# A change to a kernel

A Trainium2 kernel in Tile. Each change is traced through the code before it is run; then its result is given, and at the end why.

## The inputs

From the reference program:

~~~python
D_MODEL = 1024
BATCH = 1
SEQ = 512
DEPTH = 2
N_A_LAYERS = DEPTH // 2
N_B_LAYERS = DEPTH - N_A_LAYERS
CONV_WIDTH = 31
HEAD_DIM = 64
N_HEADS = D_MODEL // HEAD_DIM
N_KV_HEADS = N_HEADS // 4
GROUP = N_HEADS // N_KV_HEADS
WINDOW = 128
BLOCK = 128
N_BUCKETS = 32
MAX_DISTANCE = 128
D_FF = -(-8 * D_MODEL // (3 * 256)) * 256
EPS = 1e-6
NEG_INF = -1e30
kernel_name = "yoco_conformer_swa_sink_hybrid"
_drawn_inputs = setup_inputs
def setup_inputs(seed: int = 0) -> dict:
    key = jax.random.key(seed)
    ks = jax.random.split(key, 24)
    f32 = jnp.float32
    D, HD, KVD = D_MODEL, N_HEADS * HEAD_DIM, N_KV_HEADS * HEAD_DIM
    nrm = lambda k, shape, scale: jax.random.normal(k, shape, f32) * scale
    gain = lambda k, shape: 1.0 + 0.05 * jax.random.normal(k, shape, f32)
    return {
        "x": jax.random.normal(ks[0], (BATCH, SEQ, D), f32),
        "norm_mix": gain(ks[1], (DEPTH, D)),
        "norm_ffn": gain(ks[2], (DEPTH, D)),
        "conv_w_pw1": nrm(ks[3], (N_A_LAYERS, D, 2 * D), D ** -0.5),
        "conv_b_pw1": nrm(ks[4], (N_A_LAYERS, 2 * D), 0.02),
        "conv_w_dw": nrm(ks[5], (N_A_LAYERS, CONV_WIDTH, D), CONV_WIDTH ** -0.5),
        "conv_b_dw": nrm(ks[6], (N_A_LAYERS, D), 0.02),
        "conv_ln_g": gain(ks[7], (N_A_LAYERS, D)),
        "conv_ln_b": nrm(ks[8], (N_A_LAYERS, D), 0.02),
        "conv_w_pw2": nrm(ks[9], (N_A_LAYERS, D, D), D ** -0.5),
        "conv_b_pw2": nrm(ks[10], (N_A_LAYERS, D), 0.02),
        "norm_kv": gain(ks[11], (D,)),
        "w_kv": nrm(ks[12], (D, 2 * KVD), D ** -0.5),
        "w_q": nrm(ks[13], (N_B_LAYERS, D, HD), D ** -0.5),
        "w_o": nrm(ks[14], (N_B_LAYERS, HD, D), HD ** -0.5),
        "sinks": nrm(ks[15], (N_B_LAYERS, N_HEADS), 0.5),
        "rel_bias": nrm(ks[16], (N_BUCKETS, N_HEADS), 0.5),
        "ffn_w_up": nrm(ks[17], (DEPTH, D, 2 * D_FF), D ** -0.5),
        "ffn_w_down": nrm(ks[18], (DEPTH, D_FF, D), D_FF ** -0.5),
        "norm_final": gain(ks[19], (D,)),
    }
def setup_inputs(seed=0):
    import zlib
    import numpy as np
    out = dict(_drawn_inputs(seed))
    spreads = {}
    factors = {'conv_b_pw1': 3.659, 'conv_ln_b': 4.162, 'norm_kv': 4.739, 'sinks': 8.0}
    for name, (base, spread) in spreads.items():
        noise = np.random.default_rng([zlib.crc32(name.encode()), seed]).standard_normal(out[name].shape)
        drawn = base * np.exp(spread * noise) if base else spread * noise
        out[name] = __import__('jax').numpy.asarray(drawn.astype(out[name].dtype))
    for name, factor in factors.items():
        out[name] = (out[name] * factor).astype(out[name].dtype)
    return out
~~~

## The kernel

This version passes the check below. Parts that the changes do not touch are left out, as marked.

~~~python
from contextlib import ExitStack, nullcontext
import numpy as np
import concourse.bass as bass
import concourse.tile as tile
from concourse import mybir
from concourse.masks import make_identity
from concourse._compat import with_exitstack
F32 = mybir.dt.float32
F32R = mybir.dt.float32r
AF = mybir.ActivationFunctionType
ALU = mybir.AluOpType
PSUM = bass.MemoryType.PSUM
DRAM = bass.MemoryType.DRAM
P = 128
D = 1024
S = 512
FF = 2816
KT = D // P
FT = FF // P
TAPS = 31
PAD = TAPS - 1
NH = 16
HD = 64
NBLK = S // P
BAND = 2 * P
NBUCKET = 32
EPS = 1e-6
# ... lines 28 to 36 stand in the diff
ROUND_COLS = [4 * sum(ROUNDS[:ct]) for ct in range(KT + 1)]
Q_HEADS = [g * 8 + s * 4 + j for g in range(2) for j in range(4) for s in range(2)]
HEAD_COLS = np.concatenate([np.arange(h * HD, (h + 1) * HD) for h in Q_HEADS])
PARAM_COLS = {}
_c = 0
for _n, _k in (("mix0", 8), ("mix1", 8), ("ffn0", 8), ("ffn1", 8), ("b1", 16), ("bdw", 8),
               ("lng", 8), ("lnb", 8), ("b2", 8), ("kv", 8), ("fin", 8)):
    PARAM_COLS[_n] = _c
    _c += _k
NPARAM = _c
def chunk_plan():
    plan = []
    def pw1():
        plan.extend(("pw1", ct, half) for ct in range(KT) for half in range(2))
    def pw2():
        for g in range(2):
            for kp in range(KT // 2):
                plan.append(("pw2", kp, g))
    def ups(layer, lo, hi):
        for pair in range(lo, hi):
            if pair >= PLAIN[layer]:
                plan.extend(("prod", layer, pair, j) for j in range(7))
                continue
            for half in range(2):
                for which in range(2):
# ... lines 62 to 67 stand in the diff
    pw1()
    pw2()
    for part in HALVES0:
        ffn(0, *part)
    for part in range(2):
        for half in range(2):
            plan.append(("kv", part, half))
    for quarter in range(4):
        for half in range(2):
            plan.append(("q", half, quarter))
    for part in range(2):
        for g in range(2):
            for kp in range(2):
                plan.append(("o", part * 2 + kp, g))
    for part in HALVES1:
        ffn(1, *part)
    ups(1, *LAST)
    for kp in range(*LAST):
        for g in range(2):
# ... lines 87 to 98 stand in the diff
        if c[0] == "pw1":
            t = w["conv_w_pw1"][0].reshape(2, 4, P, 2, KT, P)[c[2], :, :, :, c[1]].reshape(4, P, 2 * P)
        elif c[0] in ("kv", "up", "q"):
            if c[0] == "q":
                src, half, col = q, c[1], c[2] * 256
            elif c[0] == "kv":
                src, half, col = w["w_kv"], c[2], c[1] * 256
# ... lines 106 to 118 stand in the diff
    t = np.empty((4, 32, ROUND_COLS[-1]), np.float32)
    for ct, r in enumerate(ROUNDS):
        j = TAPS - N_DIAG[ct] - 4 * r
        part = taps[j:j + 4 * r, ct].reshape(r, 4, 4, 32)
        t[:, :, ROUND_COLS[ct]:ROUND_COLS[ct + 1]] = part.transpose(1, 3, 2, 0).reshape(4, 32, 4 * r)
    return t.reshape(P, -1)
def lay_params(w):
    vecs = {
        "mix0": w["norm_mix"][0], "mix1": w["norm_mix"][1],
        "ffn0": w["norm_ffn"][0], "ffn1": w["norm_ffn"][1],
        "b1": w["conv_b_pw1"][0], "bdw": w["conv_b_dw"][0],
        "lng": w["conv_ln_g"][0], "lnb": w["conv_ln_b"][0],
        "b2": w["conv_b_pw2"][0], "kv": w["norm_kv"], "fin": w["norm_final"],
    }
    return np.concatenate([vecs[n].reshape(-1, P) for n in PARAM_COLS]).T.copy()
def band_onehot():
    dist = np.arange(128)
    half = NBUCKET // 2
    ratio = np.log(np.maximum(dist, 1).astype(np.float32) / half) / np.float32(np.log(128 / half))
    large = np.minimum(half + (ratio * (NBUCKET - half)).astype(np.int32), NBUCKET - 1)
    bucket = np.where(dist < half, dist, large)
    t = np.zeros((NBUCKET + 1, 3 * P), np.float32)
# ... lines 141 to 146 left out
def hybrid_trunk(ctx: ExitStack, tc: tile.TileContext, xT, W, prm_in, wdw_in, rnd_in, sinks, relb, onehot, fin, out):
    nc = tc.nc
    cpool = ctx.enter_context(tc.tile_pool(name="const", bufs=1))
    quads = ctx.enter_context(tc.tile_pool(name="quads", bufs=11))
    wpool = ctx.enter_context(tc.tile_pool(name="wts", bufs=4))
    tmp = ctx.enter_context(tc.tile_pool(name="tmp", bufs=5))
    small = ctx.enter_context(tc.tile_pool(name="small", bufs=4))
    ps = ctx.enter_context(tc.tile_pool(name="ps", bufs=8, space=PSUM))
    dpool = ctx.enter_context(tc.tile_pool(name="dram", bufs=1, space=DRAM))
    ctr = [0]
    def uid(s):
        ctr[0] += 1
        return f"{s}{ctr[0]}"
    def bank():
        return ps.tile([P, 512], F32, tag="bank", name=uid("bank"))
    def quad(dt=F32R):
        return quads.tile([P, 4, 512], dt, tag="quad", name=uid("quad"))
    def temp():
        return tmp.tile([P, 512], F32, tag="tmp", name=uid("tmp"))
    def f32(ap):
# ... lines 167 to 194 stand in the diff
            nc.vector.tensor_add(a12, a12, a11)
# ... lines 196 to 206 stand in the diff
                stream["dma"] += 1
                continue
            r = wpool.tile([P, 1024], F32, tag="raw", name=uid("raw"), bufs=4)
            nc.sync.dma_start(r, W[CHUNK_AT[PLAN[i]]])
            raws[i] = r
# ... lines 212 to 228 stand in the diff
            done = (nc.scalar.copy(hi, r).ins, lo_engine[0].tensor_sub(lo, r, f32(hi)).ins)
        splits[i] = (hi, lo)
        return done
    class Turn:
        last = None
        def __call__(self, op, *args, **kw):
            with tc.issue_after(self.last) if self.last is not None else nullcontext():
                self.last = op(*args, **kw).ins
    jobs, background, rate, seen = [], [], [0], [0]
    def job(gen, *points):
        jobs.append([gen, points, 0])
    def due_at(points, g):
        for (g0, n0), (g1, n1) in zip(points, points[1:]):
            if g <= g1:
                return n0 + (n1 - n0) * (g - g0) / (g1 - g0)
        return 1 << 30
    def pace():
        g = seen[0] = seen[0] + 1
# ... lines 247 to 252 left out
    def tick(n):
        while n > 0 and background:
            if next(background[0], "end") == "end":
                background.pop(0)
            else:
                n -= 1
    def flush():
        for j in jobs:
            for _ in j[0]:
                pass
        jobs.clear()
        tick(1 << 30)
    due = [0.0]
    def get(*key):
        advance()
        pace()
        due[0] += rate[0]
        tick(int(due[0]))
        due[0] -= int(due[0])
        i = stream["use"]
# ... lines 273 to 279 stand in the diff
    def in_turn(*args, **kw):
        with tc.issue_after(turn[0]) if turn[0] is not None else nullcontext():
            turn[0] = nc.tensor.matmul(*args, **kw).ins
    def mm3_in_turn(out, w, x, start, stop):
        in_turn(out, w[0], x[0], start=start, stop=False)
        in_turn(out, w[0], x[1], start=False, stop=False)
        in_turn(out, w[1], x[0], start=False, stop=stop)
    def mm3(out, w, x, start, stop, **kw):
        nc.tensor.matmul(out, w[0], x[0], start=start, stop=False, **kw)
        nc.tensor.matmul(out, w[0], x[1], start=False, stop=False, **kw)
        nc.tensor.matmul(out, w[1], x[0], start=False, stop=stop, **kw)
    class Act:
        def __init__(self, n):
            self.q = [tuple(quad() for _ in range(2)) for _ in range(-(-n // 4))]
        def __getitem__(self, i):
            a, b = self.q[i // 4]
            return a[:, i % 4, :], b[:, i % 4, :]
    HALF = (slice(0, 256), slice(256, 512))
    hT = cpool.tile([P, KT, S], F32, tag="h", name="h")
    h = [hT[:, i, :] for i in range(KT)]
    prm = cpool.tile([P, NPARAM], F32, tag="prm", name="prm")
    conv_stage = ExitStack()
    cv = conv_stage.enter_context(tc.tile_pool(name="conv", bufs=2))
    wdw = cv.tile([P, KT, TAPS], F32, tag="wdw", name="wdw", bufs=1)
# ... lines 304 to 308 left out
    for i in range(2):
        early.append(tuple(wpool.tile([P, 1024], dt, tag=tag, name=uid(tag), **kw) for dt, tag, kw in
                           ((F32, "raw", dict(bufs=4)), (F32R, "whi", {}), (F32R, "wlo", {}))))
    rnd = cv.tile([P, ROUND_COLS[-1]], F32, tag="rnd", name="rnd", bufs=1)
    nc.scalar.dma_start(early[0][0][:, 0:256], W[0][:, 0:256])
    nc.scalar.dma_start(rnd, rnd_in)
    def load_x(a, b):
        nc.sync.dma_start(hT[:, a:b, :], xT[a:b].rearrange("k p s -> p k s"))
    load_x(0, 1)
    load_x(1, 2)
    nc.sync.dma_start(early[0][0][:, 256:1024], W[0][:, 256:1024])
    load_x(2, 4)
    nc.sync.dma_start(early[1][0], W[1])
# ... lines 322 to 330 left out
    for _ in range(N_WARM):
# ... lines 332 to 343 left out
    class Rms:
        def __init__(self, bc, matmul=None):
            self.acc = {}
            self.bc = bc
            self.stage = 0
            self.matmul = matmul or nc.tensor.matmul
        def add(self, t, eng=nc.gpsimd, own=False):
            sq = temp()
            if own:
                eng.tensor_mul(sq, t, t)
            else:
                nc.scalar.square(sq, t)
            if eng in self.acc:
                eng.tensor_add(sq, self.acc[eng], sq)
            self.acc[eng] = sq
        def step1(self):
# ... lines 360 to 362 left out
            st = bank()
            parts = [(i, a) for a in self.acc.values() for i in range(NBLK)]
            for n, (i, a) in enumerate(parts):
                self.matmul(st[:, i:i + 1], a[:, i * P:(i + 1) * P], ones_c, start=n == 0, stop=n == len(parts) - 1)
            ms = small.tile([P, 4], F32, tag="ms", name=uid("ms"))
            self.had = nc.vector.tensor_scalar(ms, st[:, 0:4], 1.0 / D, EPS, op0=ALU.mult, op1=ALU.add).ins
            self.rs = small.tile([P, 4], F32, tag="rs", name=uid("rs"))
            nc.gpsimd.tensor_tensor(self.rs, ms, mhalf, op=ALU.pow)
        def step2(self):
            self.step1()
            if self.stage != 2:
                self.stage = 2
                nc.scalar.copy(self.bc, spread(self.rs, self.matmul))
            return self.bc
    def spread(cols, matmul):
        pb = bank()
        for n in range(NBLK):
            matmul(pb[:, n * P:(n + 1) * P], cols[:, n:n + 1].to_broadcast([P, P]), ident, start=n == 0,
                   stop=n == NBLK - 1, skip_group_check=True)
        return pb
    def new_bc():
        return tmp.tile([P, 512], F32, tag="rsbc", name=uid("rsbc"), bufs=1)
    def split_scaled(dst, src, g):
        nc.scalar.mul(dst[0], src, g)
        nc.vector.scalar_tensor_tensor(dst[1], src, g, f32(dst[0]), op0=ALU.mult, op1=ALU.subtract)
    def split(dst, src):
        nc.scalar.copy(dst[0], src)
        nc.vector.tensor_sub(dst[1], src, f32(dst[0]))
    def cut(pair, tok):
        return pair[0][:, tok], pair[1][:, tok]
    def down_group(keys, act_of):
        banks = [bank() for _ in range(4)]
        last = len(keys) - 1
        for ci, (key, kts) in enumerate(keys):
            whi, wlo = get(*key)
            order = [(k, m) for k in range(2) for m in range(4)]
            if ci == last:
                order = [(k, m) for m in range(4) for k in range(2)]
            for k, m in order:
                sl = slice(m * P, (m + 1) * P)
                mm3(banks[m], (whi[:, k, sl], wlo[:, k, sl]), act_of(kts + k), ci == 0 and k == 0, ci == last and k == 1)
# ... lines 404 to 409 stand in the diff
            for m in range(4):
                t = h[g * 4 + m]
# ... lines 412 to 417 stand in the diff
            rs_bc = rms.step2()
            for m in range(2):
                t1, t2 = temp(), temp()
                nc.vector.tensor_mul(t1, banks[m], rs_bc)
                nc.scalar.activation(t1, t1, AF.Silu)
                nc.vector.tensor_mul(t2, banks[2 + m], rs_bc)
                nc.gpsimd.tensor_mul(t2, t1, t2)
                split(hid[2 * (pair - lo) + m], t2)
        for pair in range(lo, hi):
            banks = [bank() for _ in range(4)]
            for half in range(2):
                for which in range(2):
                    whi, wlo = get("up", layer, pair, half, which)
                    order = [(k, m) for k in range(4) for m in range(2)]
                    if half == 1:
                        order = [(k, m) for m in range(2) for k in range(4)]
                    for k, m in order:
                        sl = slice(m * P, (m + 1) * P)
                        mm3(banks[which * 2 + m], (whi[:, k, sl], wlo[:, k, sl]), xg[half * 4 + k],
                            half == 0 and k == 0, half == 1 and k == 3)
                    if half == 0 and which == 1:
                        rms.step1()
            evac(pair, banks)
        return hid
    def right_factors(row, x):
        tiles = [str_pool[0].tile([P, 3, 1024], F32, tag="blocks", name=uid("blocks")) for _ in range(2)]
        b = [[t[:, n] for n in range(2)] for t in tiles]
        t3 = tiles[0][:, 2]
        def parts(j, src, sign=1):
            hi, lo = quad_of(j)
            if sign > 0:
                nc.scalar.copy(hi, src)
                nc.vector.tensor_sub(lo, src, f32(hi))
            else:
                nc.scalar.mul(hi, src, -1.0)
                nc.vector.scalar_tensor_tensor(lo, src, -1.0, f32(hi), op0=ALU.mult, op1=ALU.subtract)
        def quad_of(j):
            q = quads.tile([P, 2, 4, 256], F32R, tag="quad", name=uid("quad"))
            x[j] = q
            return tuple(q[:, n].rearrange("p k s -> p (k s)") for n in range(2))
        def rows(half):
            for k in range(4):
                i = half * 4 + k
                dst = tiles[half][:, 0:2].rearrange("p j (k s) -> p j k s", k=4)[:, :, k, :]
                row(i, dst)
                if k % 2:
                    yield
        (b11, b12), (b21, b22) = b
        yield from rows(0)
        parts(0, b11)
        yield
        yield from rows(1)
        parts(1, b21)
        yield
        nc.vector.tensor_sub(t3, b22, b12)
        nc.vector.tensor_sub(b12, b11, b12)
        yield
        nc.vector.tensor_add(b11, b22, b12)
        parts(2, b11, -1)
        yield
        parts(3, b12)
        yield
        parts(4, t3)
        yield
        parts(5, b22)
        yield
# ... lines 484 to 497 stand in the diff
            def product(j, dst, first, last):
                whi, wlo = get("prod", layer, pair, j)
                x = xs[j]
                for n, (k, m) in enumerate((k, m) for m in range(2) for k in range(4)):
                    sl = slice(m * P, (m + 1) * P)
                    mm3(dst[:, m * 256:(m + 1) * 256], (whi[:, k, sl], wlo[:, k, sl]), (x[:, 0, k, :], x[:, 1, k, :]),
                        first and n == 0, last and n == 7, skip_group_check=True)
            def copied(src):
                t = temp()
                nc.scalar.copy(t, src)
                return t
            product(0, a, True, False)
            nc.scalar.copy(g1, a)
            product(1, b, True, True)
            nc.vector.tensor_add(g1, b, g1)
            nc.scalar.activation(g1, g1, AF.Silu)
            product(2, a, False, False)
            nc.scalar.copy(g2, a)
            product(3, c, True, False)
            t3 = copied(c)
            product(4, a, False, False)
            nc.vector.tensor_add(t3, a, t3)
            product(5, c, False, True)
            nc.vector.tensor_add(g2, c, g2)
            nc.scalar.activation(g2, g2, AF.Silu)
# ... lines 523 to 528 stand in the diff
            self.gains = gains
            self.x, self.rms = None, None
        def on_h(self, i):
            g = self.gains[0]
            if self.x is None:
                self.x = {g: Act(KT)}
                self.rms = Rms(new_bc())
            split_scaled(self.x[g][i], h[i], col(g, i))
            self.rms.add(h[i])
        def later(self):
            for g in self.gains[1:]:
                self.x[g] = Act(KT)
# ... lines 541 to 543 left out
    def four_by(dt=F32):
        return [q[:, i, :] for q in (quad(dt), quad(dt)) for i in range(4)]
    with conv_stage:
        sk = cpool.tile([P, NH], F32, tag="sk", name="sk")
        fd = dpool.tile([16, NH, 3 * P], F32, tag="fd", name="fd")
        f1 = dpool.tile([1, NH * 3 * P], F32, tag="f1", name="f1")
        def table_in():
            nonlocal oh, lhs
            t = temp()
            oh, lhs = t[0:NBUCKET + 1, 0:3 * P], t[0:NBUCKET + 1, 3 * P:3 * P + NH]
            nc.sync.dma_start(sk, sinks.to_broadcast([P, NH]))
# ... lines 555 to 558 left out
        def table():
            pf = bank()
            fs = temp()[0:NH, 0:3 * P]
            nc.tensor.matmul(pf[0:NH, 0:3 * P], lhs, oh, start=True, stop=True)
            nc.scalar.mul(fs, pf[0:NH, 0:3 * P], -1.0)
            nc.scalar.mul(sk, sk, -1.0)
            nc.sync.dma_start(f1.rearrange("o (h k) -> (o h) k", h=NH), fs)
        def table_rows():
            nc.sync.dma_start(fd.rearrange("q h k -> q (h k)"), f1.to_broadcast([16, NH * 3 * P]))
        x = Act(KT)
        y = four_by()
        slots = four_by()
        accs = slots[4:]
        del slots[4:]
        extra = quad(F32)
# ... lines 574 to 577 left out
        tables = [quads.tile([P, 64, 32], F32, tag="quad", name=uid("tables")) for _ in range(2)]
# ... lines 579 to 591 left out
        def round_weights(cts, after=None):
# ... lines 593 to 598 left out
        for k in range(KT):
# ... lines 600 to 602 left out
            for i, a, b in {0: ((0, 0, 256),), 1: ((0, 256, 512),), 2: ((0, 512, 1024),),
                            4: ((1, 0, 256),), 5: ((1, 256, 512),), 6: ((1, 512, 1024),)}.get(k, ()):
                r, hi, lo = (t[:, a:b] for t in early[i])
# ... lines 606 to 622 left out
        held[0] = (acts.last, dves.last)
        split_limit[0] = 5
        copies = Turn()
        class Conv:
            def __init__(self, ct):
                self.ct, self.r, self.nd = ct, ROUNDS[ct], N_DVE[ct]
                self.n_diag = N_DIAG[ct]
                self.j0 = TAPS - self.n_diag - 4 * self.r
            def tap(self, j):
                return wdw[:, self.ct, j:j + 1]
            def project(self, inside):
                ct = self.ct
                self.lin, self.gt = bank(), bank()
                for half in range(2):
                    whi, wlo = get("pw1", ct, half)
                    order = [(k, w) for k in range(4) for w in (1, 0)]
                    if half:
                        order = [(k, w) for w in (1, 0) for k in range(4)] if ct else order
                    for n, (k, w) in enumerate(order):
                        sl = slice(w * P, (w + 1) * P)
# ... lines 643 to 654 left out
                self.gated = nc.vector.scalar_tensor_tensor(a[:, PAD:], self.lin, col("b1", ct), sig, op0=ALU.add,
                                                            op1=ALU.mult).ins
# ... lines 657 to 659 left out
                ad = dpool.tile([P, row], F32, tag=uid("rows"), name=uid("rowsd"))
# ... lines 661 to 672 left out
            def diagonals(self):
                self.c = [bank()[:, 0:S // 2] for _ in HALF]
                for half, tok in enumerate(HALF):
                    for n in range(self.n_diag):
                        j = TAPS - self.n_diag + n
                        in_turn(self.c[half], diag[:, n, :], self.a[:, j + tok.start:j + tok.stop], start=n == 0, stop=False,
                                skip_group_check=True)
            def rounds(self, half=None):
                if not self.n_diag:
                    self.c = bank()
                tok, c = (slice(0, S), self.c) if half is None else (HALF[half], self.c[half])
# ... lines 684 to 691 left out
            def products(self):
                ct, acc = self.ct, None
                for j in range(self.nd, self.j0):
                    pr = next_of(0, slots)
                    src = self.a[:, j:j + S]
# ... lines 697 to 705 left out
            def taps(self):
                ct, nd, c = self.ct, self.nd, bank()
                for i in range(nd):
                    src, to = self.a[:, i:i + S], y[ct] if i == nd - 1 else c
# ... lines 710 to 715 left out
            def last(self):
# ... lines 717 to 731 left out
        def sums(*cts):
            if st[0] is None:
                st[0] = bank()
            src = []
# ... lines 736 to 752 left out
        def last_sums(b, c, half):
            tok = HALF[half]
# ... lines 755 to 806 left out
        for ct, c in enumerate(convs):
# ... lines 808 to 812 left out
        for c in convs[KT - 4:KT - 1]:
            c.rounds()
            c.last()
        split_limit[0] = 1 << 30
        held[0] = (tapped.last, convs[KT - 2].joined)
# ... lines 818 to 823 left out
        for half in range(2):
            end.rounds(half)
            end.join(half)
            b = means() if b is None else b
            last_sums(b, end.c, half)
        pm, prs = scales(b)
        z = Act(KT)
        dve, act, ts = Turn(), Turn(), [temp() for _ in range(KT)]
        for i in range(KT):
            t, ln = ts[i], dict(scale=col("lng", i), bias=col("lnb", i))
# ... lines 834 to 838 left out
            else:
                act(nc.scalar.activation, t, t, AF.Silu, **ln)
                act(nc.scalar.copy, z[i][0], t)
            if i:
                dve(nc.vector.tensor_sub, z[i - 1][1], ts[i - 1], f32(z[i - 1][0]))
        dve(nc.vector.tensor_sub, z[KT - 1][1], ts[KT - 1], f32(z[KT - 1][0]))
    def pw2(z, nxt):
        for g in range(2):
            banks = down_group([(("pw2", kp, g), 2 * kp) for kp in range(KT // 2)], lambda kt: z[kt])
            for m in range(4):
                i = g * 4 + m
# ... lines 850 to 867 stand in the diff
        rs2 = n.rms.step2().rearrange("p (j s) -> p j s", j=2)
        def row(i, dst):
            nc.vector.scalar_tensor_tensor(dst, h[i].rearrange("p (j s) -> p j s", j=2), col(gain, i), rs2,
                                           op0=ALU.mult, op1=ALU.mult)
        yield from right_factors(row, x)
    def ffn_parts(layer, parts, n, on_h=None):
        gain = n.gains[0]
        right = {}
        background.append(factors(gain, n, right))
        rate[0] = 1.5
        ffn_part(layer, 0, n.x[gain], n.rms)
        flush()
        rate[0] = 0
        for part in range(1, parts):
            ffn_part(layer, part, right, None, on_h if part == parts - 1 else None)
        return right
    n0 = Next(("ffn0",))
    pw2(z, n0)
# ... lines 886 to 893 stand in the diff
        rate[0] = 2
        xkv = x["kv"]
        kq = quads.tile([P, 2, 2, 512], F32R, tag="quad", name="kq")
        vq = quads.tile([P, 4, 2, 2, HD], F32, tag="quad", name=uid("vq"))
        kb = [bank() for _ in range(2)]
        for half in range(2):
            whi, wlo = get("kv", 0, half)
            for k in range(4):
                for m in range(2):
                    sl = slice(m * P, (m + 1) * P)
                    mm3(kb[m], (whi[:, k, sl], wlo[:, k, sl]), xkv[half * 4 + k],
                        half == 0 and k == 0, half == 1 and k == 3)
        rms.step1()
        vb = [bank() for _ in range(4)]
        for half in range(2):
            whi, wlo = get("kv", 1, half)
            for k in range(4):
                xh, xl = xkv[half * 4 + k]
                for n in range(4):
                    ts = slice(n * P, (n + 1) * P)
                    mm3(vb[n][:, 0:256], (xh[:, ts], xl[:, ts]), (whi[:, k, :], wlo[:, k, :]),
                        half == 0 and k == 0, half == 1 and k == 3)
            if half == 0:
                rs_bc = rms.step2()
                rs = rms.rs
                for m in range(2):
                    t = temp()
                    nc.vector.tensor_mul(t, kb[m], rs_bc)
                    split((kq[:, 0, m, :], kq[:, 1, m, :]), t)
        flush()
        rate[0] = 0
        for n in range(4):
            nc.vector.tensor_scalar(vq[:, n].rearrange("p a g c -> p (a g c)"), vb[n][:, 0:256], rs[:, n:n + 1], None,
                                    op0=ALU.mult)
        qs, os_ = {}, {}
        turn[0] = None
        def query(gp, jp, on_step=None):
            qs[gp, jp] = None
            banks = [bank() for _ in range(2)]
            for half in range(2):
                whi, wlo = get("q", half, 2 * gp + jp)
                order = [(k, m) for k in range(4) for m in range(2)]
                if half == 1:
                    order = [(k, m) for m in range(2) for k in range(4)]
                for n, (k, m) in enumerate(order):
                    sl = slice(m * P, (m + 1) * P)
# ... lines 940 to 948 left out
        class Unit:
            def __init__(self, gp, jp, n):
                self.gp, self.jp, self.n = gp, jp, n
                self.qt = slice(n * P, (n + 1) * P)
                self.k0 = max(n - 1, 0) * P
                self.nk = 1 if n == 0 else 2
                self.w = self.nk * P
            def scores(self, first):
                gp, jp, w = self.gp, self.jp, self.w
                rows = [slice(HD * g, HD * (g + 1)) for g in range(2)]
# ... lines 959 to 996 left out
            def values(self):
                gp, jp = self.gp, self.jp
                po = bank()[:, 0:BAND]
                for kb_ in range(self.nk):
                    blk = self.k0 // P + kb_
                    for g in range(2):
                        in_turn(po[g * HD:(g + 1) * HD, :], vq[:, blk, gp, g, :], self.pts[kb_][:, g * BAND:(g + 1) * BAND],
                                start=kb_ == 0, stop=kb_ == self.nk - 1)
                if self.n == 0:
                    os_[gp, jp] = quad()
                hi, lo = (os_[gp, jp][:, 2 * a:2 * a + 2, self.qt] for a in range(2))
                src = po.rearrange("p (j q) -> p j q", j=2)
                nc.scalar.copy(hi, src)
                nc.vector.tensor_sub(lo, src, f32(hi))
        def pipeline():
            two = [[Unit(gp, jp, n) for n in (b, b + 1)] for gp in range(2) for jp in range(2) for b in range(0, NBLK, 2)]
            for t in range(len(two) + 2):
                now = two[t] if t < len(two) else ()
                for u in now:
                    u.scores(u is now[0])
# ... lines 1017 to 1030 left out
        nxt = Next(("ffn1",))
        for part in range(2):
            for g in range(2):
                chunks = [get("o", part * 2 + kp, g) for kp in range(2)]
                for ms in ((0, 1), (2, 3)):
                    banks = {m: bank() for m in ms}
                    order = [(kt, m) for kt in range(4) for m in ms]
                    for n, (kt, m) in enumerate(order):
                        sl = slice(m * P, (m + 1) * P)
                        o, k = os_[part, kt // 2], kt % 2
                        mm3_in_turn(banks[m], tuple(w[:, k, sl] for w in chunks[kt // 2]), (o[:, k, :], o[:, 2 + k, :]),
                                    kt == 0, kt == 3)
                        if part == 0 and n == 2:
                            step()
                    for m in ms:
                        i = g * 4 + m
                        nc.vector.tensor_add(h[i], banks[m], h[i])
# ... lines 1048 to 1058 stand in the diff
    chunks = {}
    class Block:
        def __init__(self, b):
            self.b, self.tok = b, slice(b * P, (b + 1) * P)
            self.banks = [bank(), bank()]
            self.ss = small.tile([P, 4], F32, tag="ss", name=uid("ss"))
            self.hg = []
            for i in range(KT):
                c = (i % 4) * P
                nc.tensor.matmul(self.banks[i // 4][:, c:c + P], h[i][:, self.tok], ident, is_transpose=True,
                                 start=i % 4 == 0, stop=False)
        def down(self, kp, g):
            if (kp, g) not in chunks:
                chunks[kp, g] = get("down", 1, kp, g)
            whi, wlo = chunks[kp, g]
            for k in range(2):
                a = cut(hid[2 * (kp - LAST[0]) + k], self.tok)
                for n, (x, w) in enumerate(((a[0], whi), (a[0], wlo), (a[1], whi))):
                    nc.tensor.matmul(self.banks[g], x, w[:, k, :], start=False, stop=kp == LAST[1] - 1 and k == 1 and n == 2)
        def half(self, g):
            ss, b = self.ss, self.banks[g]
            sq = res.tile([P, 512], F32, tag="sq", name=uid("sq"))
            nc.scalar.activation(sq, b, AF.Square, accum_out=ss[:, g:g + 1])
            if g == 0:
                nc.vector.tensor_scalar(ss[:, 2:3], ss[:, 0:1], 1.0 / D, EPS, op0=ALU.mult, op1=ALU.add)
            else:
                nc.vector.scalar_tensor_tensor(ss[:, 3:4], ss[:, 1:2], 1.0 / D, ss[:, 2:3], op0=ALU.mult, op1=ALU.add)
                rs = small.tile([P, 1], F32, tag="rs1", name=uid("rs1"))
                nc.gpsimd.tensor_tensor(rs, ss[:, 3:4], mhalf[:, 0:1], op=ALU.pow)
                self.rs = rs
            t = res.tile([P, 512], F32, tag="hg", name=uid("hg"), bufs=5)
            nc.vector.tensor_mul(t, b, gain[:, g * 512:(g + 1) * 512])
            self.hg.append(t)
        def out(self, w):
            for c in range(0, 512, w):
                for g, t in enumerate(self.hg):
                    t = t[:, c:c + w]
                    if g:
                        nc.vector.tensor_scalar(t, t, self.rs[:, 0:1], None, op0=ALU.mult)
                    else:
                        nc.scalar.mul(t, t, self.rs[:, 0:1])
                    (nc.sync if g else nc.scalar).dma_start(out[self.tok, g * 512 + c:g * 512 + c + w], t)
    pairs = range(*LAST)
    first = [Block(0), Block(1)]
# ... lines 1103 to 1117 left out
def kernel(**inputs):
# ... lines 1119 to 1134 left out
    args = [nc.dram_tensor(n, a.shape, mybir.dt.from_np(a.dtype), kind="ExternalInput").ap()
            for n, a in arrays.items()]
    args.append(nc.dram_tensor("out_0_dram", (S, D), F32, kind="ExternalOutput").ap())
# ... lines 1138 to 1141 left out
~~~

## The check

Each version is built for the chip and then run in the instruction-level simulator with its race detector on. The run must end, and the outputs must be finite and agree with the reference within bounds. A version can fail by a data race, a semaphore race, a deadlock, NaN or inf, wrong values, a read of memory that it has not written, or a refusal by the build. The simulator fills memory that was never written with NaN and refuses most reads of bytes that still belong to an earlier tile. Tile gives a tile its slot at its first write; tiles of one tag take their slots in the order in which the code first writes them, while other ready work may be reordered; a deadlock over slots is found when the kernel is built.

## Change 1, to the kernel above

~~~diff
--- before.py
+++ after.py
@@ -28,9 +28,10 @@
 NEG = -1e30
 N_WARM = 9
 HALVES0 = ((0, 2), (2, 5), (5, 8), (8, 11))
-HALVES1 = ((0, 2), (2, 6), (6, 9))
+HALVES1 = ((0, 2), (2, 5), (5, 8), (8, 9))
 PLAIN = (2, 2)
 LAST = (9, 11)
+N_DOWN = 3
 ROUNDS = (3, 4, 3, 4, 3, 4, 4, 5)
 N_DIAG = (0, 0, 0, 0, 0, 0, 0, 4)
 N_DVE = (9, 8, 9, 8, 9, 8, 8, 4)
@@ -62,6 +63,9 @@
                     plan.append(("up", layer, pair, half, which))
     def ffn(layer, lo, hi):
         ups(layer, lo, hi)
+        if hi - lo == N_DOWN:
+            plan.extend(("dprod", layer, (lo, ms), j) for ms in range(2) for j in range(7))
+            return
         for g in range(2):
             for kp in range(lo, hi):
                 plan.append(("down", layer, kp, g))
@@ -87,12 +91,14 @@
             plan.append(("down", 1, kp, g))
     return plan
 PLAN = chunk_plan()
-CHUNKS = [c for c in dict.fromkeys(PLAN) if c[0] != "prod"]
+CHUNKS = [c for c in dict.fromkeys(PLAN) if "prod" not in c[0]]
 CHUNKS += [("up", layer, pair, half, which) for layer in range(2) for pair in range(PLAIN[layer], FT // 2)
+           for which in range(2) for half in range(2)]
+CHUNKS += [("dn", layer, key, half, which) for _, layer, key, j in (c for c in PLAN if c[0] == "dprod") if j == 0
            for which in range(2) for half in range(2)]
 CHUNK_AT = {c: i for i, c in enumerate(CHUNKS)}
 def lay_weights(w):
-    out = np.empty((len(CHUNKS), P, 1024), np.float32)
+    out = np.zeros((len(CHUNKS), P, 1024), np.float32)
     q = w["w_q"][0][:, HEAD_COLS]
     o = w["w_o"][0][HEAD_COLS, :]
     for i, c in enumerate(CHUNKS):
@@ -106,13 +112,16 @@
             else:
                 src, half, col = w["ffn_w_up"][c[1]], c[3], c[4] * FF + c[2] * 256
             t = src[half * 512:(half + 1) * 512, col:col + 256].reshape(4, P, 256)
+        elif c[0] == "dn":
+            (lo, ms), half, which = c[2:]
+            t = w["ffn_w_down"][c[1]].reshape(FT // 2, 2, P, 2, 2, 256)[lo:lo + N_DOWN, half, :, which, ms]
         else:
             src = {"pw2": w["conv_w_pw2"][0], "o": o}.get(c[0])
             if src is None:
                 src = w["ffn_w_down"][c[1]]
             kp, g = c[-2], c[-1]
             t = src[kp * 256:(kp + 1) * 256, g * 512:(g + 1) * 512].reshape(2, P, 512)
-        out[i].reshape(P, t.shape[0], t.shape[2])[...] = t.transpose(1, 0, 2)
+        out[i, :, 0:t.shape[0] * t.shape[2]] = t.transpose(1, 0, 2).reshape(P, -1)
     return out
 def lay_rounds(w):
     taps = w["conv_w_dw"][0].reshape(TAPS, KT, 4, 32)
@@ -167,28 +176,36 @@
         return ap.bitcast(F32)
     stream = {"dma": 0, "split": 0, "use": 0}
     raws, splits = {}, {}
-    str_pool = [None]
-    DMA_AHEAD, SPLIT_AHEAD = 6, 3
+    str_pool, hid_pool = [None], [None]
+    SPLIT_AHEAD, dma_ahead = 3, [6]
     lo_engine = [nc.vector]
     split_limit, held = [2 * KT], [()]
     four = {}
+    def width(i):
+        return N_DOWN * 256 if PLAN[i][0] == "dprod" else 1024
     def load_block(i):
-        _, layer, pair, j = PLAN[i]
+        kind, layer, key, j = PLAN[i]
         if j == 0:
-            four[layer, pair] = str_pool[0].tile([P, 3, 1024], F32, tag="blocks", name=uid("blocks"))
+            four[kind, layer, key] = str_pool[0].tile([P, 3, 1024], F32, tag="blocks", name=uid("blocks"))
         if j < 2:
+            w = width(i)
+            def part(half, which):
+                return W[CHUNK_AT[{"prod": "up", "dprod": "dn"}[kind], layer, key, half, which]][:, 0:w]
+            f = four[kind, layer, key]
             r = raws[i] = wpool.tile([P, 1024], F32, tag="raw", name=uid("raw"), bufs=4)
-            nc.sync.dma_start(r, W[CHUNK_AT["up", layer, pair, j, 0]])
-            nc.sync.dma_start(four[layer, pair][:, j], W[CHUNK_AT["up", layer, pair, j, 1]])
+            nc.sync.dma_start(r[:, 0:w], part(j, 0))
+            nc.sync.dma_start(f[:, j, 0:w], part(0, 1))
+            nc.gpsimd.dma_start(f[:, j, 0:w], part(1 - j, 1 - j), accum_op=ALU.add)
+            if j:
+                nc.sync.dma_start(f[:, 2, 0:w], part(1, 1))
     def block(i):
-        _, layer, pair, j = PLAN[i]
-        b21, b22, s1 = (four[layer, pair][:, n] for n in range(3))
-        a11, a12 = raws[i - j], raws.get(i - j + 1)
+        kind, layer, key, j = PLAN[i]
+        w = width(i)
+        s1, s3, a22 = (four[kind, layer, key][:, n, 0:w] for n in range(3))
+        a11, a12 = raws[i - j][:, 0:w], raws[i - j + 1][:, 0:w] if j else None
         if j == 0:
             return a11
         if j == 1:
-            nc.vector.tensor_add(s1, b21, b22)
-            nc.vector.tensor_add(b21, a11, b21)
             return a12
         if j == 2:
             nc.vector.tensor_add(a11, s1, a11)
@@ -196,11 +213,11 @@
             return a11
         if j == 6:
             raws.pop(i - 6), raws.pop(i - 5)
-        return (s1, b21, a12, b22)[j - 3]
+        return (s1, s3, a12, a22)[j - 3]
     def load(upto):
         while stream["dma"] < min(len(PLAN), upto):
             i = stream["dma"]
-            if PLAN[i][0] == "prod":
+            if "prod" in PLAN[i][0]:
                 if str_pool[0] is None:
                     return
                 load_block(i)
@@ -212,17 +229,18 @@
             stream["dma"] += 1
     def advance():
         u = stream["use"]
-        load(u + DMA_AHEAD)
+        load(u + dma_ahead[0])
         while stream["split"] < min(len(PLAN), u + SPLIT_AHEAD, split_limit[0]):
             i = stream["split"]
             if i >= stream["dma"]:
                 return
             split_chunk(i)
     def split_chunk(i):
-        r = block(i) if PLAN[i][0] == "prod" else raws.pop(i)
+        r = block(i) if "prod" in PLAN[i][0] else raws.pop(i)
+        w = width(i)
         stream["split"] = i + 1
-        hi = wpool.tile([P, 1024], F32R, tag="whi", name=uid("whi"))
-        lo = wpool.tile([P, 1024], F32R, tag="wlo", name=uid("wlo"))
+        hi = wpool.tile([P, 1024], F32R, tag="whi", name=uid("whi"))[:, 0:w]
+        lo = wpool.tile([P, 1024], F32R, tag="wlo", name=uid("wlo"))[:, 0:w]
         with ExitStack() as hold:
             for ins in held[0]:
                 hold.enter_context(tc.issue_after(ins))
@@ -273,7 +291,7 @@
         assert PLAN[i] == key, (PLAN[i], key)
         stream["use"] += 1
         hi, lo = splits.pop(i)
-        n = {"pw1": 4, "kv": 4, "up": 4, "q": 4, "prod": 4}.get(key[0], 2)
+        n = {"pw1": 4, "kv": 4, "up": 4, "q": 4, "prod": 4, "dprod": N_DOWN}.get(key[0], 2)
         sh = dict(a=n)
         return tuple(w.rearrange("p (a b) -> p a b", **sh) for w in (hi, lo))
     turn = [None]
@@ -404,6 +422,9 @@
         return banks
     def ffn_part(layer, part, xg, rms=None, on_h=None):
         lo, hi = (HALVES0, HALVES1)[layer][part]
+        if hi - lo == N_DOWN:
+            down_prod(layer, lo, ffn_prod(layer, lo, hi, xg, Rights()), on_h)
+            return
         hid = ffn_prod(layer, lo, hi, xg) if rms is None else ffn_up(layer, lo, hi, xg, rms)
         for g in range(2):
             banks = down_group([(("down", layer, kp, g), 2 * (kp - lo)) for kp in range(lo, hi)], lambda kt: hid[kt])
@@ -412,6 +433,79 @@
                 nc.vector.tensor_add(t, banks[m], t)
                 if on_h is not None:
                     on_h(g * 4 + m)
+    class Rights:
+        SLOT = (1, 3, 6, 4, 5, 2, 7)
+        def __init__(self):
+            self.hi, self.lo = [], []
+        def add(self):
+            for t in (self.hi, self.lo):
+                if len(self.lo) < N_DOWN - 1:
+                    q = quads.tile([P, 8, 256], F32R, tag="quad", name=uid("quad"))
+                else:
+                    q = hid_pool[0].tile([P, 8, 256], F32R, tag="hid", name=uid("hid"))
+                t.append(q)
+        def put(self, tok):
+            return f32(self.lo[-1])[:, 0:3:2, :] if tok == HALF[1] else f32(self.lo[-1])[:, 1:4:2, :]
+        def split(self, a, b):
+            hi, lo = (t[-1][:, a:b, :] for t in (self.hi, self.lo))
+            nc.scalar.copy(hi, f32(lo))
+            nc.vector.tensor_sub(lo, f32(lo), f32(hi))
+        def finish(self):
+            r = f32(self.lo[-1])
+            last = len(self.lo) == N_DOWN
+            nc.vector.tensor_sub(r[:, 4:6], r[:, 1:3], r[:, 0:1].to_broadcast([P, 2, 256]))
+            if last:
+                self.split(1, 4)
+            nc.vector.scalar_tensor_tensor(r[:, 6], r[:, 4], -1.0, r[:, 2], op0=ALU.mult, op1=ALU.subtract)
+            nc.vector.scalar_tensor_tensor(r[:, 7], r[:, 6], -1.0, r[:, 3], op0=ALU.mult, op1=ALU.subtract)
+            if last:
+                self.split(6, 7)
+                self.split(4, 6)
+                self.split(7, 8)
+            else:
+                self.split(1, 8)
+        def factor(self, j, k):
+            return tuple(t[k][:, self.SLOT[j], :] for t in (self.hi, self.lo))
+    def down_prod(layer, lo, hid, on_h):
+        last = N_DOWN - 1
+        for ms in range(2):
+            a, b, c = (bank() for _ in range(3))
+            def rows(half, tok):
+                return hT[:, 4 * half + 2 * ms:4 * half + 2 * ms + 2, tok]
+            def add(half, tok, src, op=ALU.add):
+                t = rows(half, tok)
+                nc.vector.tensor_tensor(t, t, src.rearrange("p (m s) -> p m s", m=2), op=op)
+            def product(j, w, dst, ks, first, stop):
+                order = [(k, m) for m in range(2) for k in ks] if len(ks) > 1 else [(k, m) for k in ks for m in range(2)]
+                for n, (k, m) in enumerate(order):
+                    sl = slice(m * P, (m + 1) * P)
+                    mm3(dst[:, m * 256:(m + 1) * 256], (w[0][:, k, sl], w[1][:, k, sl]), hid.factor(j, k),
+                        first and n == 0, stop and n == len(order) - 1, skip_group_check=True)
+            def whole(j, dst, first, stop):
+                product(j, get("dprod", layer, (lo, ms), j), dst, range(N_DOWN), first, stop)
+            w0, w1 = (get("dprod", layer, (lo, ms), j) for j in range(2))
+            product(0, w0, a, range(last), True, False)
+            product(1, w1, b, range(last), True, False)
+            product(0, w0, a, [last], False, False)
+            add(0, HALF[0], a)
+            product(1, w1, b, [last], False, True)
+            add(0, HALF[0], b)
+            whole(2, a, False, False)
+            add(0, HALF[1], a)
+            whole(3, c, True, False)
+            add(1, HALF[1], c, ALU.subtract)
+            whole(4, a, False, False)
+            add(1, HALF[1], a, ALU.subtract)
+            whole(5, c, False, True)
+            add(0, HALF[1], c)
+            if on_h is not None:
+                for m in range(2):
+                    on_h(2 * ms + m)
+            whole(6, a, False, True)
+            add(1, HALF[0], a, ALU.subtract)
+            if on_h is not None:
+                for m in range(2):
+                    on_h(4 + 2 * ms + m)
     def ffn_up(layer, lo, hi, xg, rms):
         hid = Act(2 * (hi - lo))
         def evac(pair, banks):
@@ -484,14 +578,19 @@
         nc.vector.tensor_sub(b21, b11, b21)
         parts(6, b21)
         yield
-    def ffn_prod(layer, lo, hi, xs):
-        hid = Act(2 * (hi - lo))
+    def ffn_prod(layer, lo, hi, xs, rights=None):
+        hid = Act(2 * (hi - lo)) if rights is None else rights
         for pair in range(lo, hi):
             a, b, c = (bank() for _ in range(3))
             g1, g2 = temp(), temp()
             def halves(t):
                 return t.rearrange("p (m s) -> p m s", m=2)
             def hidden(u, g, tok):
+                if rights is not None:
+                    if tok == HALF[1]:
+                        rights.add()
+                    nc.vector.scalar_tensor_tensor(rights.put(tok), halves(u), -1.0, halves(g), op0=ALU.mult, op1=ALU.mult)
+                    return
                 i = 2 * (pair - lo)
                 nc.vector.scalar_tensor_tensor(g, u, -1.0, g, op0=ALU.mult, op1=ALU.mult)
                 split(tuple(q[:, i % 4:i % 4 + 2, tok] for q in hid.q[i // 4]), halves(g))
@@ -523,6 +622,8 @@
             hidden(t3, g2, HALF[1])
             product(6, a, False, True)
             hidden(a, g1, HALF[0])
+            if rights is not None:
+                rights.finish()
         return hid
     class Next:
         def __init__(self, gains):
@@ -850,18 +951,23 @@
                 nc.vector.scalar_tensor_tensor(h[i], banks[m], col("b2", i), h[i], op0=ALU.add, op1=ALU.add)
                 nxt.on_h(i)
     attn = ExitStack()
-    table_pool = attn.enter_context(tc.tile_pool(name="table", bufs=1))
-    bias = table_pool.tile([P, NH, BAND], F32, tag="bias", name="bias", bufs=1)
-    blocks = ExitStack()
-    str_pool[0] = blocks.enter_context(tc.tile_pool(name="blocks", bufs=2))
+    def open_blocks():
+        blocks = ExitStack()
+        str_pool[0] = blocks.enter_context(tc.tile_pool(name="blocks", bufs=2))
+        hid_pool[0] = blocks.enter_context(tc.tile_pool(name="hid", bufs=2))
+        dma_ahead[0] = 9
+        return blocks
+    def close_blocks(blocks):
+        blocks.close()
+        str_pool[0] = hid_pool[0] = None
+        dma_ahead[0] = 6
+    blocks = open_blocks()
     def read_bias():
         for p in range(0, P, 16):
             yield
             nc.sync.dma_start(bias[p:p + 16, :, :],
                               bass.AP(tensor=fd.tensor, offset=fd.offset + 127 - p,
                                       ap=[[NH * 3 * P - 1, 16], [3 * P, NH], [1, BAND]]))
-    base = seen[0]
-    job(read_bias(), (base + 6, 0), (base + 36, 9))
     def factors(gain, n, x):
         for _ in range(4):
             yield
@@ -886,8 +992,9 @@
     nxt = Next(("kv", "mix1"))
     if True:
         ffn_parts(0, 4, n0, nxt.on_h)
-        blocks.close()
-        str_pool[0] = None
+        close_blocks(blocks)
+        bias = attn.enter_context(tc.tile_pool(name="table", bufs=1)).tile([P, NH, BAND], F32, tag="bias", name="bias")
+        job(read_bias(), (seen[0], 0), (seen[0] + 4, 9))
         at = attn.enter_context(tc.tile_pool(name="attn", bufs=2))
         x, rms = nxt.x, nxt.rms
         background.append(nxt.later())
@@ -1048,11 +1155,10 @@
                         if part == 1:
                             nxt.on_h(i)
     attn.close()
-    blocks = ExitStack()
-    str_pool[0] = blocks.enter_context(tc.tile_pool(name="blocks", bufs=2))
-    right = ffn_parts(1, 3, nxt)
+    blocks = open_blocks()
+    right = ffn_parts(1, len(HALVES1), nxt)
     hid = ffn_prod(1, *LAST, right)
-    blocks.close()
+    close_blocks(blocks)
     res = ctx.enter_context(tc.tile_pool(name="res", bufs=2))
     gain = res.tile([P, D], F32, tag="gain", name="gain", bufs=1)
     nc.sync.dma_start(gain, fin.to_broadcast([P, D]))
~~~

### Trace

1. The hunks, in order.
- Constants: `HALVES1` becomes four parts, and `N_DOWN = 3` is new.
- `chunk_plan`: a part of three pairs now plans 14 `dprod` entries in place of its `down` entries.
- `CHUNKS` / `lay_weights`: `dn` chunks of 3*256 = 768 columns are added, zero padded to 1024.
- `load_block` / `block`: sums now come from accumulating DMAs into `f[:, j]`; tags `blocks` (bufs=2) and `raw` (bufs=4).
- `DMA_AHEAD` 6 becomes `dma_ahead[0]`; `split_chunk` and `get` take a width.
- `ffn_part`, `Rights`, `down_prod`, `hidden`: new right factors in tags `quad` and `hid`; banks `a`, `b`, `c`.
- `open_blocks` / `close_blocks`: pools `blocks` and `hid` (2 x 8 KiB), with read-ahead 9 while open and 6 otherwise.
- `bias` and `read_bias` move to after the blocks are closed. Layer 1 uses `len(HALVES1)`.

2. Chunk layout. For `dn`, `reshape(FT // 2, 2, P, 2, 2, 256)[lo:lo + 3, half, :, which, ms]` gives (3, P, 256). The transpose gives P x 768, which fits `out[i, :, 0:768]`. `get` views the 768 columns as a=3, b=256, and `down_prod` indexes k < 3 and 128-column slices m < 2. Indices and shapes agree.

3. Weight sums. At j=0, `f[:, 0]` gets part(0,1) and then accumulates part(1,1). At j=1, `f[:, 1]` gets part(0,1) and accumulates part(0,0), while `f[:, 2]` gets part(1,1). The old code formed s1 = b21 + b22 and b21 = a11 + b21 from the same chunks, so the values match.
Is the accumulate ordered after the plain write? The Trainium skill's DMA page says a DMA reading what another wrote must wait on that one's semaphore. Both name the same tile bytes, so Tile adds that wait. It also puts accumulation on GpSimd only, and the line is `nc.gpsimd.dma_start(..., accum_op=ALU.add)`. This closes.

4. Space. Layer 0 had `bias`, 16*256*4 = 16 KiB, beside `blocks`. Now `hid`, 2 x 8*256*4 = 16 KiB, stands there, and `bias` is opened after `close_blocks`. The sum in layer 0 is unchanged. Layer 1 opens the pools after `attn.close()`.

5. Moved bias. `read_bias` is a generator, so `bias` is looked up only when it runs, after its assignment. By the `flush()` following the kv chunks it is drained, before any `Unit` in `pipeline` is scored. The reads find written bytes.

6. `down_prod` accumulators. Bank `a` has `start` only on product 0, first trip. Its second column half is first written without it; the clear covers the whole 2 KiB bank, so that half is overwritten. Products 0 over `[0, 1]` and then `[2]` cover the three k values. Mid-group reads of `a` are synchronised by Tile, and the PSUM page allows them.

7. Read-ahead 9 against the two `blocks` slots, in steady state. A new block's j=0 at index i is loaded at use u = i-8. By the previous advance, splits had reached (u-1)+3 = i-6 exclusive, so index i-8, j=6 of the block two back, is already split. The two slots suffice between products. This closes for consecutive blocks.

8. Tag `blocks` has a second user: `right_factors` takes two tiles of it, `tiles[0]` and `tiles[1]`. Can the weight stream's first block be written between their first writes?
Count gets from the start of `ffn_parts(0, ...)`. Part (0, 2) is plain (`PLAIN` = 2): 8 `up` gets at 0..7, 4 `down` gets at 8..11, and the first `prod` at 12. `load(u + 9)` covers index 12 once u+9 > 12, so at get u=4. With 6 it was u=7.

9. Generator progress then. `get` runs `advance()` first and ticks afterwards, at `rate[0] = 1.5`. Gets 0..3 tick 1, 2, 1, 2 = 6; a leftover fraction in `due` below 1 still gives 6.
In `factors`, ticks 1-4 are the bare `yield`s. Tick 5 runs `rms.step2()` and rows 0, 1 into `tiles[0]`. Tick 6 runs rows 2, 3. Tick 7 runs `parts(0, b11)`. Tick 8 is the first `row` of `rows(1)`, the first write of `tiles[1]`.
So at get 4 the advance comes after 6 ticks: `tiles[0]` is written and `tiles[1]` is not. `str_pool[0]` is already set by `open_blocks()`, so `load_block(12)` runs and writes its tile F with `nc.sync.dma_start(f[:, j, 0:w], part(0, 1))`.
At 6, seven gets came first, at least 10 ticks, and `tiles[1]` had been written at tick 8. That resolves why the earlier version was safe. Lines 247-252 of `pace` are left out; what is printed there handles jobs, and `tick` is called from `get`.

10. Consequence. The first writes of tag `blocks` in code order are `tiles[0]`, F, `tiles[1]`, with two slots. `tiles[1]` must wait for `tiles[0]` or F to be released.
- `tiles[0]` holds b11, b12 and t3. `nc.vector.tensor_sub(t3, b22, b12)` and `nc.vector.tensor_sub(b21, b11, b21)` read it together with b21 and b22 in `tiles[1]`, so its release needs `tiles[1]`.
- F is read until the split of j=6, `(s1, s3, a12, a22)[3]`. Each split takes a `whi` and a `wlo` slot, four of each, freed by the matmuls of products in order.

11. Can those splits finish without `tiles[1]`? Product 0 uses x[0], made by `parts(0, b11)`, so it can run and free its pair. Product 1 uses x[1] = `parts(1, b21)`, which lies in `tiles[1]`. Splits j=1..4 then hold all four `whi` slots; of these only j=1 is next to be used, and it waits for x[1]. Splits j=5 and 6 wait for slots, so F is not released. The cycle is `tiles[1]` -> F -> split 6 -> product 1 -> x[1] -> `tiles[1]`.
The `flush()` after part 0 cannot help, as it comes after F's write.

12. Layer 1. `HALVES1[0]` is (0, 2) too, with the same 12 gets, rate and read-ahead, so the same order arises there.

13. Remaining places. `Rights.add` allocates two pairs from `quad` and the last pair from `hid`; `finish` fills slots 4 to 7 from 0 to 3 before splitting them. The forms shown are legal SBUF vector and scalar operands.

14. Weighing. The layout, accumulation and bias move close. The read-ahead of 9 places F between the two factor tiles in a fixed code order, so the slot cycle occurs on every schedule and is met when the kernel is built. The forecast is a deadlock over the `blocks` slots.

Verdict before the run: it deadlocks (chance of passing: 8 in 100).

### Result

The version deadlocked.

~~~text
DeadlockException: Deadlock detected!
Tile blocks254_1765 (needed by I-1859, InstTensorScalarPtr from kernel.py::976) is waiting for a slot of tag 'blocks' of pool 'blocks' (bufs=2); all of that tag's slots are held by blocks253_1764, blocks263_1814.
Tile raw333_2350 (needed by I-2351, InstDMACopy from kernel.py::196) is waiting for a slot of tag 'raw' of pool 'wts' (bufs=4); all of that tag's slots are held by raw268_1850, raw300_2078, raw308_2119, raw325_2307.
Tile whi315_2214 (needed by I-2216, InstTensorCopy from kernel.py::247) is waiting for a slot of tag 'whi' of pool 'wts' (bufs=4); all of that tag's slots are held by whi301_2082, whi309_2126, whi311_2155, whi313_2185.
If the tiles on a line above must be live at the same time, raise bufs= for their tag or give some of them another tag.
  line 1244, in kernel: with tile.TileContext(nc, schedule_with_timeline_sim=True) as tc:
~~~

## Trying a fix

Steps 8 to 11 found it: blocks254 is `tiles[1]` of `right_factors`, held off by blocks253 (`tiles[0]`) and blocks263 (the stream's first block), in a tag of bufs=2. The whi315 line is the blocked split. A repair must write both factor tiles before that block. A second slip, in `finish`: `self.split(1, 4)` leaves residuals that `r[:, 6]` and `r[:, 7]` then read.

~~~diff
--- before.py
+++ after.py
@@ -456,8 +456,9 @@
             nc.vector.tensor_sub(r[:, 4:6], r[:, 1:3], r[:, 0:1].to_broadcast([P, 2, 256]))
             if last:
-                self.split(1, 4)
+                self.split(1, 2)
             nc.vector.scalar_tensor_tensor(r[:, 6], r[:, 4], -1.0, r[:, 2], op0=ALU.mult, op1=ALU.subtract)
             nc.vector.scalar_tensor_tensor(r[:, 7], r[:, 6], -1.0, r[:, 3], op0=ALU.mult, op1=ALU.subtract)
             if last:
+                self.split(2, 4)
                 self.split(6, 7)
                 self.split(4, 6)
@@ -956,5 +957,4 @@
         str_pool[0] = blocks.enter_context(tc.tile_pool(name="blocks", bufs=2))
         hid_pool[0] = blocks.enter_context(tc.tile_pool(name="hid", bufs=2))
-        dma_ahead[0] = 9
         return blocks
     def close_blocks(blocks):
@@ -985,4 +985,5 @@
         flush()
         rate[0] = 0
+        dma_ahead[0] = 9
         for part in range(1, parts):
             ffn_part(layer, part, right, None, on_h if part == parts - 1 else None)
~~~

At read-ahead 6 the first block comes at get 7, after ten ticks, so both factor tiles stand first in both layers. After `flush()` the 9 starts; two blocks hold two `blocks` and four `raw` slots, each released by splits that need no later block. Slots 2 and 3 now stay whole until `r[:, 6]` and `r[:, 7]` are made. The risks are another slot cycle over `quad` or `raw`, and values in the new down products. Chance of passing: 80 in 100.

The patched version was refused by the build.

~~~text
DOES NOT COMPILE: [INTERNAL_ERROR] [NCC_INLA001] Unhandled exception with message: === BIR verification failed ===
Reason: Instruction output is consumed by FP32r matmult I-2834 but is not rounded to FP32r
Instruction: I-2305
Opcode: TensorScalarPtr
Instruction Source: (TensorScalarPtr: I-2305)Source Kernel "kernel:"File "kernel.py",line 593
Output index: 0
Argument AP:
Access Pattern: [[2048,128],[512,2],[1,256]]
Offset: 0
Memory Location: {quad323_2304}@SB<0,59136>(128x8192)#Internal DebugInfo: <quad323_2304||[128, 8, 256]>
[cut]
~~~

### A second try, on top of the first

The `blocks` deadlock is gone; a second fault that it hid now shows, and the first try left it in. I-2305 at line 593 writes quad323, a tile [128, 8, 256], from offset 0 with step 512: slots 0 and 2, the pattern of `rights.put(HALF[1])`. That target is `f32(self.lo[-1])`, an F32R tile written through an F32 view, and the FP32r matmul I-2834 consumes that output. `put` for HALF[0] and the sums of `finish` write the same tile unrounded. Overwriting slots in place later does not satisfy the verifier, and rounding the values at once would lose their low parts. The full values therefore need F32 tiles of their own, as in `right_factors`. `g1`, `g2` and two further `temp()` tiles supply these without new space. The message is cut after this report.

~~~diff
--- before.py
+++ after.py
@@ -445,25 +445,17 @@
                     q = hid_pool[0].tile([P, 8, 256], F32R, tag="hid", name=uid("hid"))
                 t.append(q)
-        def put(self, tok):
-            return f32(self.lo[-1])[:, 0:3:2, :] if tok == HALF[1] else f32(self.lo[-1])[:, 1:4:2, :]
-        def split(self, a, b):
-            hi, lo = (t[-1][:, a:b, :] for t in (self.hi, self.lo))
-            nc.scalar.copy(hi, f32(lo))
-            nc.vector.tensor_sub(lo, f32(lo), f32(hi))
-        def finish(self):
-            r = f32(self.lo[-1])
-            last = len(self.lo) == N_DOWN
-            nc.vector.tensor_sub(r[:, 4:6], r[:, 1:3], r[:, 0:1].to_broadcast([P, 2, 256]))
-            if last:
-                self.split(1, 2)
-            nc.vector.scalar_tensor_tensor(r[:, 6], r[:, 4], -1.0, r[:, 2], op0=ALU.mult, op1=ALU.subtract)
-            nc.vector.scalar_tensor_tensor(r[:, 7], r[:, 6], -1.0, r[:, 3], op0=ALU.mult, op1=ALU.subtract)
-            if last:
-                self.split(2, 4)
-                self.split(6, 7)
-                self.split(4, 6)
-                self.split(7, 8)
-            else:
-                self.split(1, 8)
+        def finish(self, g1, g2):
+            self.add()
+            t0, t1, d, e = (t.rearrange("p (m s) -> p m s", m=2) for t in (g1, g2, temp(), temp()))
+            def parts(slots, src):
+                split(tuple(t[-1][:, slots, :] for t in (self.hi, self.lo)), src)
+            parts(slice(1, 4, 2), t0)
+            nc.vector.tensor_sub(d[:, 0, :], t0[:, 0, :], t1[:, 0, :])
+            nc.vector.tensor_sub(d[:, 1, :], t1[:, 1, :], t1[:, 0, :])
+            nc.vector.scalar_tensor_tensor(e[:, 0, :], d[:, 0, :], -1.0, t1[:, 1, :], op0=ALU.mult, op1=ALU.subtract)
+            nc.vector.scalar_tensor_tensor(e[:, 1, :], e[:, 0, :], -1.0, t0[:, 1, :], op0=ALU.mult, op1=ALU.subtract)
+            parts(slice(6, 8), e)
+            parts(slice(4, 6), d)
+            parts(slice(2, 3), t1[:, 1:2, :])
         def factor(self, j, k):
             return tuple(t[k][:, self.SLOT[j], :] for t in (self.hi, self.lo))
@@ -589,7 +581,5 @@
             def hidden(u, g, tok):
                 if rights is not None:
-                    if tok == HALF[1]:
-                        rights.add()
-                    nc.vector.scalar_tensor_tensor(rights.put(tok), halves(u), -1.0, halves(g), op0=ALU.mult, op1=ALU.mult)
+                    nc.vector.scalar_tensor_tensor(g, u, -1.0, g, op0=ALU.mult, op1=ALU.mult)
                     return
                 i = 2 * (pair - lo)
@@ -625,5 +615,5 @@
             hidden(a, g1, HALF[0])
             if rights is not None:
-                rights.finish()
+                rights.finish(g1, g2)
         return hid
     class Next:
~~~

Every F32R slot is now written by `split`, whose two writes the other factors already use; full values live in F32 temps. Slots 1 to 7 are filled, and slot 0 is never read. A pair needs `g1`, `g2`, `t3` and two more, five of the five `tmp` slots, with `t3` released by its product; quads and pools stay at their sizes. A further fault in the products or a slot cycle on hardware-order waits remains possible. Chance of passing: 82 in 100.

The patched version passed the check.

The run confirms the slot order and F32 temps together; the patched version was not run on a chip. No run tested the residual slip alone. The patch cures both reported faults. It gives up read-ahead 9 during part 0 of each layer, and forming the full values inside the factor tiles. Slots 1 and 3 are still split first, and slot 2 is split last. "A repair must write both factor tiles before that block" is too narrow: the message itself offers more `bufs` or another tag.

## Why change 1 failed

The check's stated rule decides the deadlock: slots go in the code order of first writes. Before the change, read-ahead 6 protected these lines, since index 12 was loaded at get 7, when `tiles[1]` had been written.

The second fault has another rule, which the build's refusal gives: an instruction's output that an FP32r matmul consumes must be rounded to FP32r. For the hidden values the kernel kept to it before the change: `hidden` formed them in F32 temps, and `split` wrote their F32R factors from them.

On a chip. The build stops while the instructions are being ordered, so no program exists and nothing reaches a chip.

The trace in hindsight. For the deadlock, steps 8 to 11 decided it, and they hold. Step 9 partly rested on the left-out body of `pace`; the result settles that doubt, since the stream's block did precede the write to `tiles[1]`. The first try's count of ten ticks rests on the same left-out lines; that the deadlock was gone in its build bears it out. Step 12's repeat in layer 1 was not run as a fault.

Step 7 tested the two `blocks` slots but not the four `raw` slots under read-ahead 9. The patched version passed with that read-ahead after part 0.

Step 13 does not hold. It called the operand forms legal, yet the build refused a write through `f32(self.lo[-1])`. Slots 4 to 7 are indeed filled before they are split, but the step passed over their sources: in the last pair `self.split(1, 4)` leaves only residuals in slots 2 and 3 before `r[:, 2]` and `r[:, 3]` are read. The build never got far enough to show those values. The patched version forms both sums from F32 tiles that the splits leave whole.

To carry over. When a change raises a prefetch distance, recount for every tag the prefetcher shares with a background generator which tile is first written when; a tile slipped between two that must live together can close a slot cycle, where the tag has no slot to spare and that tile's release waits for the second of the two. Where a change also builds matmul factors in place, check that what is written into a tile that the FP32r matmul reads is rounded, also where it is overwritten in place later, and that no later sum reads a value already cut to its residual.
